# A change to a kernel

A Trainium2 kernel in Tile for eight cores. Each change is traced through the code before it is run; then its result is given, and at the end why.

## The inputs

From the reference program:

~~~python
D_MODEL = 1024
BATCH = 1
SEQ = 1024
DEPTH = 1
D_MIX = D_MODEL
HEAD_DIM = 64
ATTN_WIDTH = D_MIX // 2
CONV_WIDTH = D_MIX - ATTN_WIDTH
N_HEADS = ATTN_WIDTH // HEAD_DIM
N_KV_HEADS = 2
GQA_GROUP = N_HEADS // N_KV_HEADS
KV_WIDTH = N_KV_HEADS * HEAD_DIM
N_CONV_GROUPS = CONV_WIDTH // HEAD_DIM
WINDOW = 128
CONV_K = 3
IN_WIDTH = ATTN_WIDTH + 2 * KV_WIDTH + 3 * CONV_WIDTH
N_KEYS = 128
N_EXPERTS = N_KEYS * N_KEYS
PEER_HEADS = 8
PEER_TOPK = 16
D_KEY = 256
D_HALF = D_KEY // 2
PEER_CHUNK = 128
EPS = 1e-6
NEG = -1e30
kernel_name = "hybrid_swa_sink_shortconv_peer_adaln"
_drawn_inputs = setup_float32
def setup_float32(seed: int = 0) -> dict:
    key = jax.random.key(0)
    ks = jax.random.split(key, 20)
    D = D_MODEL
    f32 = jnp.float32
    return {
        "x": jax.random.normal(ks[0], (BATCH, SEQ, D), f32),
        "c": jax.random.normal(ks[1], (BATCH, D), f32),
        "w_ada": jax.random.normal(ks[2], (D, 6 * D), f32) * D ** -0.5,
        "b_ada": jax.random.normal(ks[3], (6 * D,), f32) * 0.02,
        "norm1_g": 1.0 + 0.02 * jax.random.normal(ks[4], (D,), f32),
        "w_in": jax.random.normal(ks[5], (D, IN_WIDTH), f32) * D ** -0.5,
        "b_in": jax.random.normal(ks[6], (IN_WIDTH,), f32) * 0.02,
        "attn_sinks": jax.random.normal(ks[7], (N_HEADS,), f32) * 0.5,
        "conv_w": jax.random.normal(ks[8], (CONV_K, CONV_WIDTH), f32) * CONV_K ** -0.5,
        "attn_out_g": 1.0 + 0.02 * jax.random.normal(ks[9], (ATTN_WIDTH,), f32),
        "conv_out_g": 1.0 + 0.02 * jax.random.normal(ks[10], (CONV_WIDTH,), f32),
        "w_out": jax.random.normal(ks[11], (D_MIX, D), f32) * D_MIX ** -0.5,
        "b_out": jax.random.normal(ks[12], (D,), f32) * 0.02,
        "norm2_g": 1.0 + 0.02 * jax.random.normal(ks[13], (D,), f32),
        "w_query": jax.random.normal(ks[14], (D, PEER_HEADS * D_KEY), f32) * D ** -0.5,
        "peer_keys1": jax.random.normal(ks[15], (PEER_HEADS, N_KEYS, D_HALF), f32) * D_HALF ** -0.5,
        "peer_keys2": jax.random.normal(ks[16], (PEER_HEADS, N_KEYS, D_HALF), f32) * D_HALF ** -0.5,
        "peer_u": jax.random.normal(ks[17], (N_EXPERTS, D), f32) * D ** -0.5,
        "peer_v": jax.random.normal(ks[18], (N_EXPERTS, D), f32) * PEER_HEADS ** -0.5,
        "final_g": 1.0 + 0.02 * jax.random.normal(ks[19], (D,), f32),
    }
def setup_float32(seed=0):
    import zlib
    import numpy as np
    out = dict(_drawn_inputs(seed))
    spreads = {}
    factors = {'norm1_g': 2.99,
     'b_in': 2.671,
     'attn_sinks': 173.701,
     'attn_out_g': 14.636,
     'conv_out_g': 14.258,
     'b_out': 10.459,
     'norm2_g': 10.682,
     'final_g': 21.519}
    for name, (base, spread) in spreads.items():
        noise = np.random.default_rng([zlib.crc32(name.encode()), seed]).standard_normal(out[name].shape)
        drawn = base * np.exp(spread * noise) if base else spread * noise
        out[name] = __import__('jax').numpy.asarray(drawn.astype(out[name].dtype))
    for name, factor in factors.items():
        out[name] = (out[name] * factor).astype(out[name].dtype)
    return out
def setup_inputs():
    return {k: jnp.asarray(v).astype(jnp.bfloat16) for k, v in setup_float32(0).items()}
~~~

## The kernel

This version passes the check below. Parts that the changes do not touch are left out, as marked.

~~~python
from concourse import mybir
import concourse.bass as bass
BF = mybir.dt.bfloat16
F16 = mybir.dt.float16
F32 = mybir.dt.float32
I32 = mybir.dt.int32
ALU = mybir.AluOpType
ACT = mybir.ActivationFunctionType
AX = mybir.AxisListType
C8 = ("core_a", "core_b", "hbm")
RG = [list(range(8))]
BIG = 1e30
# ... lines 13 to 20 left out
class DmaPacer:
    def __init__(self, tc, depth):
        self.tc, self.depth, self.past = tc, depth, []
    def __call__(self, eng, out, in_):
        d = eng.dma_start(out=out, in_=in_)
        if len(self.past) >= self.depth:
            self.tc.add_manual_dep(
# ... lines 28 to 30 left out
                reason="pace",
            )
        self.past.append(d)
        return d
def kernel(tc, ins, outs):
    nc = tc.nc
    out = outs[0]
    x = ins["x"]
    v, s, g, pe = nc.vector, nc.scalar, nc.gpsimd, nc.tensor
    with (
        tc.sbuf_pool(name="const", bufs=1) as cp,
        tc.sbuf_pool(name="big", bufs=1) as bp_,
        tc.psum_pool(name="ps", bufs=4) as pp,
        tc.manual_schedule(engines={mybir.EngineType.PE, mybir.EngineType.Activation, mybir.EngineType.DVE, mybir.EngineType.Pool, mybir.EngineType.SP}),
    ):
        def pbig(shape, dt=F32):
            return pp.tile(shape, dt, name="pbig", tag="pbig", bufs=4)
        K = 1024
# ... lines 49 to 59 stand in the diff
            ib0=188 * K, ib1=188 * K + 256, cand=188 * K + 512, cand2=190 * K + 128, t16c=191 * K + 768,
            lists=192 * K + 256, pa0=193 * K, pa1=193 * K + 512, pb0=194 * K, pb1=194 * K + 256, gv=194 * K + 512, lT=195 * K,
            y=181 * K, fjunk=185 * K, yo=187 * K,
        )
        class BP:
            def tile(self, shape, dt, name, bufs=1):
                return bp_.tile(shape, dt, name=name, tag=name, bufs=bufs, offset=OFF[name])
        bp = BP()
        def psm(shape, dt=F32):
            return pp.tile(shape, dt, name="psm", tag="psm", bufs=4)
        def pbig(shape, dt=F32):
            return pp.tile(shape, dt, name="pbig", tag="pbig", bufs=4)
# ... lines 72 to 80 left out
        s.dma_start(out=rows0[0:8, :], in_=ins["c"][0, :].rearrange("(k p) -> k p", p=128))
        s.dma_start(out=rows0[8:14, :], in_=ins["b_ada"][:].rearrange("(k p) -> k p", p=128))
# ... lines 83 to 87 left out
        pace = DmaPacer(tc, 3)
        wada = bp.tile([128, 8, 768], BF, name="wada")
        w_ada_v = ins["w_ada"].rearrange("(k p) n -> p k n", p=128)
        for q in range(4):
            pace(nc.sync, wada[:, 2 * q : 2 * q + 2, :], w_ada_v[:, 2 * q : 2 * q + 2, :])
        flag = cp.tile([128, 1], F32, name="flag")
        nc.sync.dma_start(out=flag[:], in_=ftab[:, bass.ds(pid, 1)])
        rows = cp.tile([62, 128], BF, name="rows")
        def vrow(r0, n, src):
# ... lines 97 to 105 stand in the diff
        vrow(34, 4, ins["attn_out_g"][:].rearrange("(k p) -> k p", p=128))
        vrow(38, 4, ins["conv_out_g"][:].rearrange("(k p) -> k p", p=128))
        vrow(42, 8, ins["b_out"][:].rearrange("(k p) -> k p", p=128))
        bv = cp.tile([1, 128], BF, name="bv")
        g.dma_start(out=bv[:], in_=b_in[640:768].rearrange("(o n) -> o n", o=1))
        sinks = cp.tile([128, 8], BF, name="sinks")
        g.dma_start(out=sinks[:], in_=ins["attn_sinks"][:].partition_broadcast(128))
        win = bp.tile([128, 8, 2304], BF, name="win")
# ... lines 114 to 147 stand in the diff
        for t_ in (idb, idh, idf):
            v.tensor_scalar(out=t_[:], in0=jmp[:], scalar1=0.0, scalar2=None, op0=ALU.is_equal)
        onesb = cp.tile([128, 128], BF, name="onesb")
        v.memset(onesb[:], 1.0)
        halfs = cp.tile([128, 128], BF, name="halfs")
        v.memset(halfs[:], 0.0)
        v.memset(halfs[0:64, 0:64], 1.0)
        v.memset(halfs[64:128, 64:128], 1.0)
        mask = cp.tile([128, 256], BF, name="mask")
        v.tensor_scalar(out=mask[:, 128:256], in0=jmp[:], scalar1=0.0, scalar2=BIG, op0=ALU.is_gt, op1=ALU.mult)
        v.tensor_scalar(out=mask[:, 0:128], in0=jmp[:], scalar1=0.0, scalar2=BIG, op0=ALU.is_le, op1=ALU.mult)
        def rsqrt(out, in_, n, r=slice(0, 128)):
            s.activation(out=out, in_=in_, func=ACT.Ln, scale=1.0 / n, bias=epst[r, 0:1])
            s.activation(out=out, in_=out, func=ACT.Exp, scale=-0.5)
        vp0 = psm([128, 14], BF)
        pe.transpose(vp0[:], rows0[:], idb[0:14, 0:14])
        vc0 = cp.tile([128, 14], F32, name="vc0")
        v.tensor_copy(out=vc0[:], in_=vp0[:])
        cc = vc0[:, 0:8]
        t1 = cp.tile([128, 8], F32, name="t1")
# ... lines 168 to 177 stand in the diff
        for i, xt in enumerate((xo, xp)):
            junk = bp.tile([128, 1024], BF, name="junk")
            s.activation(out=junk[:], in_=xt[:], func=ACT.Square, accum_out=ss[:, i : i + 1])
        rsqrt(rs[:], ss[:], 1024)
        for i, xt in enumerate((xo, xp)):
            xn = bp.tile([128, 1024], F16, name="xn", bufs=2)
            v.tensor_scalar(out=xn[:], in0=xt[:], scalar1=rs[:, i : i + 1], scalar2=None, op0=ALU.mult)
            xns.append(xn)
        hps = [pbig([128, 4, 256], F16) for _ in range(2)]
# ... lines 187 to 205 stand in the diff
            iotab = cp.tile([128, 128], BF, name="iotab")
            g.iota(iotab[:], pattern=[[1, 128]], base=0, channel_multiplier=0, allow_small_or_imprecise_dtypes=True)
            iotai = cp.tile([128, 4, 128], I32, name="iotai")
# ... lines 209 to 216 left out
            vps = psm([128, 62], BF)
            pe.transpose(vps[:], rows[:], idb[0:62, 0:62])
            vc = cp.tile([128, 62], F32, name="vc")
            v.tensor_copy(out=vc[:], in_=vps[:])
            fbig = cp.tile([128, 1], F32, name="fbig")
            v.tensor_scalar(out=fbig[:], in0=flag[:], scalar1=BIG, scalar2=None, op0=ALU.mult)
            fnot = cp.tile([128, 1], F32, name="fnot")
            v.tensor_scalar(out=fnot[:], in0=flag[:], scalar1=-1.0, scalar2=1.0, op0=ALU.mult, op1=ALU.add)
            v.tensor_scalar(out=mask[:, 0:128], in0=mask[:, 0:128], scalar1=fbig[:, 0:1], scalar2=None, op0=ALU.max)
            nsink = cp.tile([128, 8], F32, name="nsink")
            v.tensor_scalar(out=nsink[:], in0=sinks[:], scalar1=-1.0, scalar2=None, op0=ALU.mult)
            cc_.wait_inc(cc_.sems[0], inc, acquire=[ada[:]])
        adf = ada[:].rearrange("p a b -> p (a b)")
        gs1 = cp.tile([128, 8], F32, name="gs1")
        v.scalar_tensor_tensor(out=gs1[:], in0=adf[:, 8:16], scalar=1.0, in1=vc[:, 0:8], op0=ALU.add, op1=ALU.mult)
# ... lines 232 to 238 stand in the diff
        gb = cp.tile([128, 8], F32, name="gb")
        v.tensor_tensor(out=gb[:], in0=adf[:, 16:24], in1=vc[:, 42:50], op=ALU.mult)
        xT = bp.tile([128, 8, 128], F32, name="xT")
        for k in range(8):
            s.activation(out=xT[:, k, :], in_=xTps[:, k, :], func=ACT.Identity, bias=gb[:, k : k + 1])
# ... lines 244 to 266 stand in the diff
            vo = kvps[:, 256 + 128 * t : 384 + 128 * t]
            for k in range(8):
                pe.matmul(vo, lhsT=hT[:, k, 128 * t : 128 * t + 128], rhs=win[:, k, 640:768], start=(k == 0), stop=False)
            pe.matmul(vo, lhsT=onesb[0:1, :], rhs=bv[0:1, :], start=False, stop=True)
        vv = bp.tile([128, 2, 128], F16, name="vv")
        s.copy(out=vv[:], in_=kvps[:, 256:512].rearrange("p (t n) -> p t n", t=2))
        banks = []
        for c2 in range(2):
            for b in range(2):
                sp = pbig([128, 2, 256])
# ... lines 277 to 296 stand in the diff
        def conv_mm(c):
            cu = psm([128, 512])
            for i in range(2):
                w0 = 1280 + 512 * i + 128 * c
                for k in range(8):
                    pe.matmul(cu[:, 130 * i : 130 * i + 130], lhsT=win[:, k, w0 : w0 + 128], rhs=hT[:, k, 126:256], start=(k == 0), stop=(k == 7))
            for k in range(8):
                w0 = 768 + 128 * c
                pe.matmul(cu[:, 260:388], lhsT=win[:, k, w0 : w0 + 128], rhs=hT[:, k, 128:256], start=(k == 0), stop=(k == 7))
            return cu
        def conv_z(c, cu):
            cg = bp.tile([128, 130], F32, name="cg", bufs=2)
            s.activation(out=cg[:], in_=cu[:, 0:130], func=ACT.Identity, bias=vc[:, 26 + c : 27 + c])
            v.scalar_tensor_tensor(out=z[:, c, :], in0=cu[:, 130:260], scalar=vc[:, 30 + c : 31 + c], in1=cg[:], op0=ALU.add, op1=ALU.mult)
            v.tensor_scalar(out=z[:, c, 0:2], in0=z[:, c, 0:2], scalar1=fnot[:, 0:1], scalar2=None, op0=ALU.mult)
        def conv_taps(c, cu):
            for t in range(3):
                pe.matmul(cu[:, 0:128], lhsT=dgw[:, 4 * t + c, :], rhs=z[:, c, t : t + 128], start=(t == 0), stop=(t == 2))
        def conv_y(c, cu):
            bg = bp.tile([128, 130], F32, name="cg", bufs=2)
            s.activation(out=bg[:, 0:128], in_=cu[:, 260:388], func=ACT.Identity, bias=vc[:, 22 + c : 23 + c])
            v.tensor_tensor(out=yc[:, c, :], in0=cu[:, 0:128], in1=bg[:, 0:128], op=ALU.mult)
        def p_transpose(i):
            h0 = banks[i][0]
# ... lines 321 to 391 stand in the diff
        x1q = bp.tile([128, 8, 128], BF, name="x1q")
        for pb_ in range(4):
            mps = pbig([128, 2, 128])
            for dd in range(2):
                d = 2 * pb_ + dd
                for k in range(8):
                    pe.matmul(mps[:, dd, :], lhsT=wout[:, k, 128 * d : 128 * d + 128], rhs=mixT[:, k, :], start=(k == 0), stop=(k == 7))
            for dd in range(2):
# ... lines 400 to 408 stand in the diff
        for d in range(8):
            xr = bp.tile([128, 128], F32, name="xr", bufs=4)
            v.scalar_tensor_tensor(out=xr[:], in0=x1T[:, d, :], scalar=gs2[:, d : d + 1], in1=rsB[:], op0=ALU.mult, op1=ALU.mult)
            s.activation(out=h2T[:, d, :], in_=xr[:], func=ACT.Identity, bias=adf[:, 24 + d : 25 + d])
        vt = bp.tile([128, 16, 1024], BF, name="vt")
        pv_v = ins["peer_v"].rearrange("(k p) n -> p k n", p=128)
        for q in range(8):
            pace(nc.sync, vt[:, 2 * q : 2 * q + 2, :], pv_v[:, 2 * q : 2 * q + 2, :])
        hall = bp.tile([128, 8, 8, 128], F16, name="hall")
        hall_cc = tc.collective(replica_groups=RG, shared_outs=[hall[:]], sems=1)
        cc_ = hall_cc.__enter__()
# ... lines 420 to 458 stand in the diff
            for hh in range(4):
                w0 = (4 * hq + hh) * 256 + 128 * i
                for k in range(8):
                    pe.matmul(qp[:, hh, :], lhsT=wq[:, k, w0 : w0 + 128], rhs=h2T[:, k, :], start=(k == 0), stop=(k == 7))
            qr = bp.tile([128, 4, 128], F16, name="qr", bufs=2)
            s.copy(out=qr[:], in_=qp[:])
            return qr
        def score_group(hq, i, qr):
            sp = psm([128, 4, 128])
            for hh in range(4):
                pe.matmul(sp[:, hh, :], lhsT=qr[:, hh, :], rhs=keyT[:, i, 4 * hq + hh, :], start=True, stop=True)
            pk = bp.tile([128, 4, 128], F32, name="pk", bufs=2)
            v.scalar_tensor_tensor(
                out=pk[:].bitcast(I32), in0=sp[:].bitcast(I32), scalar=-128, in1=iotai[:],
                op0=ALU.bitwise_and, op1=ALU.bitwise_or,
            )
            pk2 = bp.tile([128, 4, 128], F32, name="pk2", bufs=2)
            hd = range(4)
            tt = [t16[i][:, 4 * hq + hh, :] for hh in hd]
            for hh in hd:
                v.max(out=tt[hh][:, 0:8], in_=pk[:, hh, :])
            for hh in hd:
# ... lines 481 to 494 stand in the diff
            v.tensor_scalar(out=vl[:].bitcast(I32), in0=t16[i][:].bitcast(I32), scalar1=-128, scalar2=None, op0=ALU.bitwise_and)
            ii = bp.tile([128, 8, 16], I32, name="ii%d" % i)
# ... lines 497 to 499 left out
            vals.append(vl)
            idx.append(ib)
        cand = bp.tile([128, 8, 50], F32, name="cand")
        o = 0
        for a in range(8):
            n = nb[a]
            v.tensor_tensor(
                out=cand[:, :, o : o + n], in0=vals[0][:, :, a : a + 1].to_broadcast([128, 8, n]),
                in1=vals[1][:, :, 0:n], op=ALU.add,
            )
            o += n
        v.tensor_tensor(
            out=cand[:, :, 42:50], in0=vals[0][:, :, 8:16], in1=vals[1][:, :, 0:1].to_broadcast([128, 8, 8]), op=ALU.add,
# ... lines 513 to 523 left out
        for i in range(2):
# ... lines 525 to 537 left out
            v.tensor_tensor(
                out=ohv, in0=ohv, in1=idx[i][:].unsqueeze(2).to_broadcast([128, 8, 16, 16]), op=ALU.mult,
# ... lines 540 to 560 stand in the diff
        v.tensor_copy(out=gm[:], in_=gv[:, :, 0:1])
        v.tensor_tensor(out=gv[:], in0=gv[:], in1=gm[:].to_broadcast([128, 8, 16]), op=ALU.subtract)
        s.activation(out=gv[:], in_=gv[:], func=ACT.Exp)
        gsum = cp.tile([128, 8], F32, name="gsum")
        v.tensor_reduce(out=gsum[:], in_=gv[:], axis=AX.X, op=ALU.add)
        v.reciprocal(out=gsum[:], in_=gsum[:])
        v.tensor_tensor(
# ... lines 568 to 573 stand in the diff
        lT = bp.tile([128, 3, 128], BF, name="lT")
        v.tensor_copy(out=lT[:], in_=lps[:])
        iota16 = bp.tile([128, 128, 16], BF, name="iota16")
        v.tensor_copy(out=iota16[:], in_=iotab[:].unsqueeze(2).to_broadcast([128, 128, 16]))
        wrecv = bp.tile([128, 8, 8, 16, 16], BF, name="wrecv")
        def one_hots(p):
            a1 = bp.tile([128, 128, 16], BF, name="a1", bufs=2)
            a2 = bp.tile([128, 128, 16], BF, name="a2", bufs=2)
            sel = [lT[:, i, 16 * p : 16 * p + 16].unsqueeze(1).to_broadcast([128, 128, 16]) for i in range(3)]
            v.tensor_tensor(out=a1[:], in0=sel[0], in1=iota16[:], op=ALU.is_equal)
            v.tensor_tensor(out=a2[:], in0=sel[1], in1=iota16[:], op=ALU.is_equal)
            v.tensor_tensor(out=a1[:], in0=sel[2], in1=a1[:], op=ALU.mult)
            return a1, a2
        ohs = []
        wincs = []
        with tc.collective(replica_groups=RG, shared_outs=[wrecv[:, p] for p in range(8)], sems=8) as cc_:
            def w_piece(p):
                a1, a2 = ohs[p]
                ws = bp.tile([128, 128, 16], BF, name="wsend", bufs=3)
                for t4 in range(4):
                    wp = psm([128, 4, 128])
                    for t in range(4):
                        tt = 4 * t4 + t
                        pe.matmul(wp[:, t, :], lhsT=a2[:, :, tt], rhs=a1[:, :, tt], start=True, stop=True)
                    s.copy(out=ws[:, :, 4 * t4 : 4 * t4 + 4], in_=wp[:].rearrange("p t i -> p i t"))
                wincs.append(cc_.remote_dma_broadcast_einops(
                    wrecv[:, p], ws[:], remote_sem=cc_.sems[p], rearrange="R p (S a) t -> S p R a t"))
            ohs.append(one_hots(0))
# ... lines 602 to 610 stand in the diff
        y = bp.tile([128, 1024], F32, name="y")
        fjunk = bp.tile([128, 1024], BF, name="fjunk")
# ... lines 613 to 615 left out
        ya = bp.tile([128, 8, 1024], BF, name="ya")
        x1f = x1[:].rearrange("p a b -> p (a b)")
# ... lines 618 to 624 stand in the diff
            )
            return gt
        rincs = {}
        sums = {}
        with tc.collective(
            replica_groups=RG, shared_outs=[recv[:, p] for p in range(8)] + [ya[32 * q : 32 * q + 32] for q in range(4)], sems=13,
        ) as cc_:
            def send(p, key, cs):
                rincs[key] = cc_.remote_dma_broadcast_einops(
                    recv[:, p, cs], prs[p][:, cs], remote_sem=cc_.sems[key], rearrange="R (S a) n -> S (R a) n")
            def mm2(p, gt):
                pr_ = bp.tile([128, 1024], BF, name="prin", bufs=3)
                prs[p] = pr_
                for hf in range(2):
                    op_ = pbig([128, 512])
                    for e in range(16):
                        pe.matmul(
                            op_[:], lhsT=gt[:, e].rearrange("p r t -> p (r t)"), rhs=vt[:, e, 512 * hf : 512 * hf + 512],
                            start=(e == 0), stop=(e == 15),
                        )
                    cs = slice(512 * hf, 512 * hf + 512)
# ... lines 646 to 650 left out
            def add_up(p):
                q = p // 2
                r = slice(32 * q, 32 * q + 32)
                if p % 2 == 0:
                    sums[q] = [psm([128, 512]) for _ in range(2)]
                if p < 7:
                    cc_.wait_inc(cc_.sems[p], rincs[p], acquire=[recv[:, p]])
                for hf in range(2):
                    cs = slice(512 * hf, 512 * hf + 512)
                    if p == 7:
                        cc_.wait_inc(cc_.sems[7 + hf], rincs[7 + hf], acquire=[recv[:, 7, cs]])
                    pe.matmul(sums[q][hf][r, :], lhsT=fold[:, p % 2, :], rhs=recv[:, p, cs], start=(p % 2 == 0), stop=(p % 2 == 1))
            def final(q):
                r = slice(32 * q, 32 * q + 32)
                for hf in range(2):
                    cs = slice(512 * hf, 512 * hf + 512)
                    v.tensor_tensor(out=y[r, cs], in0=sums[q][hf][r, :], in1=x1f[r, cs], op=ALU.add)
                    s.activation(out=fjunk[r, cs], in_=y[r, cs], func=ACT.Square, accum_out=fs[r, hf : hf + 1])
                v.tensor_tensor(out=fs[r, 0:1], in0=fs[r, 0:1], in1=fs[r, 1:2], op=ALU.add)
                rsqrt(fr[r], fs[r, 0:1], 1024, r)
                v.scalar_tensor_tensor(out=yo[r], in0=y[r], scalar=fr[r, 0:1], in1=fg[r], op0=ALU.mult, op1=ALU.mult)
                inc = cc_.remote_dma_broadcast_einops(ya[r], yo[r], remote_sem=cc_.sems[9 + q], repeat="R p n -> S p R n")
# ... lines 673 to 681 stand in the diff
                    if p % 2 == 0:
                        final(p // 2 - 1)
            add_up(7)
            final(3)
~~~

## The check

Each version is built for the chip and then run in the instruction-level simulator with its race detector on. The run must end, and the outputs must be finite and agree with the reference within bounds. A version can fail by a data race, a semaphore race, a deadlock, NaN or inf, wrong values, a read of memory that it has not written, or a refusal by the build. The simulator fills memory that was never written with NaN and refuses most reads of bytes that still belong to an earlier tile. Tile gives a tile its slot at its first write; tiles of one tag take their slots in the order in which the code first writes them, while other ready work may be reordered; a deadlock over slots is found when the kernel is built. The race detector takes semaphore waits and drains, with what follows from them, as order. Queue order serves between TensorE's matmuls and transposes, except in the row-tile case below; on another engine it does not order a compute instruction's write after an earlier compute instruction's read, whatever the distance. It also counts as data races, when nothing orders them, two engines on one PSUM bank and 32-partition quadrant, reads included; two matmuls from different row tiles of one tiling mode into one bank and quadrant; and two Pool instructions in which different Q7 cores both read or both write the same 16 partitions, the cores being counted from each operand's start partition. A wait on an engine's compute instruction covers its earlier compute instructions. Most reads of SBUF or PSUM bytes last written under another tensor's name are refused, padding included.

## Change 1, to the kernel above

~~~diff
--- before.py
+++ after.py
@@ -49,11 +49,11 @@
         OFF = dict(
             win=0, xo=36 * K, xp=38 * K, xn=40 * K, hT=44 * K, dgw=40 * K, hall=0, wrecv=16 * K, ya=0,
             wada=48 * K, wout=60 * K, cg=76 * K, z=77 * K + 128, ysq=79 * K + 256, junk=76 * K, vt=48 * K,
-            wq=81 * K, gt=81 * K, prin=89 * K, recv=95 * K, iota16=89 * K, a1=93 * K, a2=101 * K,
+            wq=81 * K, gt=81 * K, prin=149 * K, recv=95 * K, iota16=89 * K, a1=93 * K, a2=101 * K,
             ug=113 * K,
-            unat=149 * K, wsend=149 * K,
+            unat=149 * K, unatb=48 * K, keysn=36 * K, wsend=149 * K,
             x1T=161 * K, h2T=165 * K, keyT=167 * K, fg=171 * K,
-            xT=173 * K, x1=173 * K, dg=177 * K, pr=177 * K, pT=181 * K, qT=185 * K, kT=186 * K, kT2=196 * K, vv=186 * K + 512, mixT=187 * K,
+            xT=173 * K, x1=173 * K, dg=177 * K, pr=177 * K, pT=181 * K, qT=185 * K, kT=186 * K, vv=186 * K + 512, mixT=187 * K,
             osq=189 * K, on=191 * K, yc=192 * K, yr=194 * K, x1q=177 * K, xr=179 * K,
             qr=36 * K, pk=38 * K, pk2=42 * K, oh0=181 * K, oh1=177 * K,
             t16_0=185 * K, t16_1=185 * K + 512, vl0=186 * K, vl1=186 * K + 512, ii0=187 * K, ii1=187 * K + 512,
@@ -97,9 +97,9 @@
             g.dma_start(out=rows[r0 : r0 + n, :], in_=src)
         b_in = ins["b_in"]
         vrow(0, 8, ins["norm1_g"][:].rearrange("(k p) -> k p", p=128))
-        vrow(16, 5, b_in[0:640].rearrange("(k p) -> k p", p=128))
-        for b in range(2):
-            g.dma_start(out=rows[21:22, 64 * b : 64 * b + 64], in_=b_in[576 - 64 * b : 640 - 64 * b].rearrange("(o n) -> o n", o=1))
+        g.dma_start(
+            out=rows[16:20, :].rearrange("c (g e) -> c g e", g=2), in_=b_in[0:512].rearrange("(g c e) -> c g e", g=2, c=4))
+        vrow(20, 2, b_in[512:768].rearrange("(k p) -> k p", p=128))
         vrow(22, 12, b_in[768:2304].rearrange("(k p) -> k p", p=128))
         vrow(50, 12, ins["conv_w"].rearrange("t (k p) -> (t k) p", p=128))
         vrow(8, 8, ins["norm2_g"][:].rearrange("(k p) -> k p", p=128))
@@ -114,34 +114,16 @@
         w_in_v = ins["w_in"].rearrange("(k p) n -> p k n", p=128)
         for q in range(4):
             pace(nc.sync, win[:, 2 * q : 2 * q + 2, 0:768], w_in_v[:, 2 * q : 2 * q + 2, 0:768])
-        for k in range(8):
-            pace(nc.sync, win[:, k, 768:2304], w_in_v[:, k, 768:2304])
+        for h in range(2):
+            for kh in range(2):
+                ks = slice(4 * kh, 4 * kh + 4)
+                for gi in range(3):
+                    cs = slice(768 + 512 * gi + 256 * h, 1024 + 512 * gi + 256 * h)
+                    pace(nc.sync, win[:, ks, cs], w_in_v[:, ks, cs])
         wout = bp.tile([128, 8, 1024], BF, name="wout")
         w_out_v = ins["w_out"].rearrange("(k p) n -> p k n", p=128)
         for q in range(4):
             pace(nc.sync, wout[:, 2 * q : 2 * q + 2, :], w_out_v[:, 2 * q : 2 * q + 2, :])
-        keys = []
-        kn = bp.tile([128, 2, 8, 128], BF, name="unat", bufs=3)
-        for nm in ("peer_keys1", "peer_keys2"):
-            kt = kn[:, len(keys)]
-            pace(nc.sync, kt, ins[nm].rearrange("h n d -> n h d"))
-            keys.append(kt)
-        u_v = ins["peer_u"].rearrange("(k p) n -> p k n", p=128)
-        unat = []
-        def load_u(q):
-            ut = bp.tile([128, 2, 1024], BF, name="unat", bufs=3)
-            pace(nc.sync, ut[:], u_v[:, 2 * q : 2 * q + 2, :])
-            unat.append(ut)
-        for q in range(2):
-            load_u(q)
-        wq = bp.tile([128, 8, 2048], BF, name="wq")
-        w_q_v = ins["w_query"].rearrange("(k p) n -> p k n", p=128)
-        for q in range(8):
-            pace(nc.sync, wq[:, :, 256 * q : 256 * q + 256], w_q_v[:, :, 256 * q : 256 * q + 256])
-        for q in range(2, 8):
-            load_u(q)
-        fg = bp.tile([128, 1024], BF, name="fg")
-        pace(nc.sync, fg[:], ins["final_g"][:].partition_broadcast(128))
         idb = cp.tile([128, 128], BF, name="idb")
         idh = cp.tile([128, 128], F16, name="idh")
         idf = cp.tile([128, 128], F32, name="idf")
@@ -168,10 +150,8 @@
         s.activation(out=t1[:], in_=cc, func=ACT.Exp, scale=-1.0)
         v.tensor_scalar(out=t1[:], in0=t1[:], scalar1=1.0, scalar2=None, op0=ALU.add)
         v.reciprocal(out=t1[:], in_=t1[:])
-        v.tensor_tensor(out=t1[:], in0=t1[:], in1=cc, op=ALU.mult)
-        sil = cp.tile([128, 8, 2], BF, name="sil")
-        v.tensor_copy(out=sil[:, :, 0], in_=t1[:])
-        v.tensor_tensor(out=sil[:, :, 1], in0=t1[:], in1=sil[:, :, 0], op=ALU.subtract)
+        sil = cp.tile([128, 8], F16, name="sil")
+        v.tensor_tensor(out=sil[:], in0=t1[:], in1=cc, op=ALU.mult)
         ss = cp.tile([128, 2], F32, name="ss")
         rs = cp.tile([128, 2], F32, name="rs")
         xns = []
@@ -187,19 +167,21 @@
         for i, xn in enumerate(xns):
             for k in range(8):
                 pe.transpose(hps[k // 4][:, k % 4, 128 * (1 - i) : 256 - 128 * i], xn[:, 128 * k : 128 * k + 128], idh[:])
-        xTps = psm([128, 8, 128], BF)
+        xTps = pbig([128, 8, 128], BF)
         for k in range(8):
             pe.transpose(xTps[:, k, :], xo[:, 128 * k : 128 * k + 128], idb[:])
-        aps = psm([128, 6, 2])
+        aps = psm([128, 6])
         for j in range(6):
             for k in range(8):
                 pe.matmul(
-                    aps[:, j, :], lhsT=wada[:, k, 128 * j : 128 * j + 128], rhs=sil[:, k, :],
+                    aps[:, j : j + 1], lhsT=wada[:, k, 128 * j : 128 * j + 128], rhs=sil[:, k : k + 1],
                     start=(k == 0), stop=(k == 7),
                 )
+        warm = pbig([128, 512])
+        for _ in range(8):
+            pe.matmul(warm[:], lhsT=idh[:], rhs=xns[0][:, 0:512], start=True, stop=True)
         amine = cp.tile([128, 6], F32, name="amine")
-        v.tensor_tensor(out=amine[:], in0=aps[:, :, 0], in1=vc0[:, 8:14], op=ALU.add)
-        v.tensor_tensor(out=amine[:], in0=aps[:, :, 1], in1=amine[:], op=ALU.add)
+        v.tensor_tensor(out=amine[:], in0=aps[:], in1=vc0[:, 8:14], op=ALU.add)
         ada = cp.tile([128, 8, 6], F32, name="ada")
         with tc.collective(replica_groups=RG, shared_outs=[ada[:]], sems=1) as cc_:
             inc = cc_.remote_dma_broadcast_einops(ada[:], amine[:], remote_sem=cc_.sems[0], repeat="R p k -> S p R k")
@@ -232,7 +214,7 @@
         hT = bp.tile([128, 8, 256], F16, name="hT")
         for k in range(8):
             src = hps[k // 4][:, k % 4, :]
-            if k in (1, 4, 6):
+            if k >= 4:
                 s.activation(out=hT[:, k, :], in_=src, func=ACT.Identity, scale=gs1[:, k : k + 1], bias=adf[:, k : k + 1])
             else:
                 v.tensor_scalar(out=hT[:, k, :], in0=src, scalar1=gs1[:, k : k + 1], scalar2=adf[:, k : k + 1], op0=ALU.mult, op1=ALU.add)
@@ -244,23 +226,38 @@
         dgw = bp.tile([128, 12, 128], F16, name="dgw")
         for i in range(12):
             v.tensor_scalar(out=dgw[:, i, :], in0=idh[:], scalar1=vc[:, 50 + i : 51 + i], scalar2=None, op0=ALU.mult)
+        keysn = bp.tile([128, 2, 8, 128], BF, name="keysn")
+        for i, nm in enumerate(("peer_keys1", "peer_keys2")):
+            pace(nc.sync, keysn[:, i], ins[nm].rearrange("h n d -> n h d"))
+        keys = [keysn[:, 0], keysn[:, 1]]
+        nwq = [0]
+        u_v = ins["peer_u"].rearrange("(k p) n -> p k n", p=128)
+        unat = []
+        wq = bp.tile([128, 8, 2048], BF, name="wq")
+        w_q_v = ins["w_query"].rearrange("(k p) n -> p k n", p=128)
+        def load_u(q):
+            ut = bp.tile([128, 2, 1024], BF, name="unatb" if 3 <= q < 6 else "unat", bufs=3)
+            pace(nc.sync, ut[:], u_v[:, 2 * q : 2 * q + 2, :])
+            unat.append(ut)
+        def load_wq(q):
+            pace(nc.sync, wq[:, :, 256 * q : 256 * q + 256], w_q_v[:, :, 256 * q : 256 * q + 256])
+        for kind in "uuwwwwuuwwwwuuuu":
+            (load_u if kind == "u" else load_wq)(len(unat) if kind == "u" else nwq[0])
+            nwq[0] += kind == "w"
+        fg = bp.tile([128, 1024], BF, name="fg")
+        pace(nc.sync, fg[:], ins["final_g"][:].partition_broadcast(128))
         kvps = psm([128, 512])
         for k in range(8):
             pe.matmul(kvps[:, 0:256], lhsT=win[:, k, 512:640], rhs=hT[:, k, :], start=(k == 0), stop=(k == 7))
-        kps2 = psm([128, 256])
-        for b in range(2):
-            for k in range(8):
-                pe.matmul(kps2[64 * b : 64 * b + 64, :], lhsT=win[:, k, 576 - 64 * b : 640 - 64 * b], rhs=hT[:, k, :], start=(k == 0), stop=(k == 7))
         kT = bp.tile([128, 256], F16, name="kT")
         s.activation(out=kT[:], in_=kvps[:, 0:256], func=ACT.Identity, bias=vc[:, 20:21])
-        kT2 = bp.tile([128, 256], F16, name="kT2")
-        s.activation(out=kT2[:], in_=kps2[:], func=ACT.Identity, bias=vc[:, 21:22])
         qps = psm([128, 4, 128])
         qT = bp.tile([128, 4, 128], F16, name="qT")
         for c in range(4):
             for k in range(8):
-                w = win[:, k, 128 * c : 128 * c + 128]
-                pe.matmul(qps[:, c, :], lhsT=w, rhs=hT[:, k, 128:256], start=(k == 0), stop=(k == 7))
+                for b in range(2):
+                    w = win[:, k, 256 * b + 64 * c : 256 * b + 64 * c + 64]
+                    pe.matmul(qps[64 * b : 64 * b + 64, c, :], lhsT=w, rhs=hT[:, k, 128:256], start=(k == 0), stop=(k == 7))
         for c in range(4):
             v.tensor_scalar(out=qT[:, c, :], in0=qps[:, c, :], scalar1=vc[:, 16 + c : 17 + c], scalar2=-0.125, op0=ALU.add, op1=ALU.mult)
         for t in range(2):
@@ -277,20 +274,20 @@
                 hd = slice(64 * b, 64 * b + 64)
                 for cc2 in range(2):
                     c = 2 * c2 + cc2
-                    pe.matmul(sp[:, cc2, :], lhsT=qT[hd, c, :], rhs=(kT if b == c2 else kT2)[hd, :], start=True, stop=False)
+                    pe.matmul(sp[:, cc2, :], lhsT=qT[hd, c, :], rhs=kT[hd, :], start=True, stop=False)
                     pe.matmul(sp[:, cc2, :], lhsT=idb[:], rhs=mask[:], start=False, stop=True)
-                banks.append((4 * c2 + b, sp))
+                banks.append((4 * b + 2 * c2, sp))
         den = cp.tile([128, 8], F32, name="den")
         sk = cp.tile([128, 8], F32, name="sk")
         pr = bp.tile([128, 8, 256], BF, name="pr")
         pT = bp.tile([128, 8, 2, 128], BF, name="pT")
         negm = cp.tile([128, 8], F32, name="negm")
         for i, (h0, sp) in enumerate(banks):
-            hs = slice(h0, h0 + 3, 2)
+            hs = slice(h0, h0 + 2)
             v.tensor_reduce(out=negm[:, hs], in_=sp[:], axis=AX.X, op=ALU.min)
             v.tensor_tensor(out=negm[:, hs], in0=negm[:, hs], in1=nsink[:, hs], op=ALU.min)
             for j in range(2):
-                h = h0 + 2 * j
+                h = h0 + j
                 s.activation(out=pr[:, h, :], in_=sp[:, j, :], func=ACT.Exp, scale=-1.0, bias=negm[:, h : h + 1], accum_out=den[:, h : h + 1])
         yc = bp.tile([128, 4, 128], F32, name="yc")
         z = bp.tile([128, 4, 130], F16, name="z")
@@ -321,71 +318,87 @@
             tp = pbig([128, 2, 2, 128], BF)
             for j in range(2):
                 for jj in range(2):
-                    pe.transpose(tp[:, j, jj, :], pr[:, h0 + 2 * j, 128 * jj : 128 * jj + 128], idb[:])
-            v.tensor_copy(out=pT[:, h0 : h0 + 3 : 2], in_=tp[:])
+                    pe.transpose(tp[:, j, jj, :], pr[:, h0 + j, 128 * jj : 128 * jj + 128], idb[:])
+            v.tensor_copy(out=pT[:, h0 : h0 + 2], in_=tp[:])
+        def pair_norm(pr2):
+            c0 = 2 * pr2
+            ysq = bp.tile([128, 2, 128], BF, name="ysq", bufs=2)
+            s.activation(out=ysq[:], in_=yc[:, c0 : c0 + 2, :], func=ACT.Square)
+            yss = psm([128, 256])
+            pe.matmul(yss[:], lhsT=halfs[:], rhs=ysq[:].rearrange("p a b -> p (a b)"), start=True, stop=True)
+            return yss
+        def pair_out(pr2, yss):
+            c0 = 2 * pr2
+            yrv = yr[:, c0 : c0 + 2, :].rearrange("p a b -> p (a b)")
+            rsqrt(yrv, yss[:], 64)
+            for c in (c0, c0 + 1):
+                v.scalar_tensor_tensor(out=mixT[:, 4 + c, :], in0=yc[:, c, :], scalar=vc[:, 38 + c : 39 + c], in1=yr[:, c, :], op0=ALU.mult, op1=ALU.mult)
+        yr = bp.tile([128, 4, 128], F32, name="yr")
         cus = {}
+        cus[0] = conv_mm(0)
         p_transpose(0)
         p_transpose(1)
-        cus[0] = conv_mm(0)
         conv_z(0, cus[0])
+        cus[1] = conv_mm(1)
         p_transpose(2)
         p_transpose(3)
         ops_ = psm([128, 8, 64])
         for h0, _ in banks:
             for j in range(2):
-                h = h0 + 2 * j
+                h = h0 + j
                 for jj in range(2):
                     pe.matmul(ops_[:, h, :], lhsT=pT[:, h, jj, :], rhs=vv[:, jj, 64 * (h // 4) : 64 * (h // 4) + 64], start=(jj == 0), stop=(jj == 1))
+        conv_z(1, cus[1])
+        conv_taps(0, cus[0])
         v.tensor_tensor(out=sk[:], in0=sinks[:], in1=negm[:], op=ALU.add)
         s.activation(out=sk[:], in_=sk[:], func=ACT.Exp)
         osq = bp.tile([128, 8, 64], F32, name="osq")
         s.activation(out=osq[:], in_=ops_[:], func=ACT.Square)
-        conv_taps(0, cus[0])
-        cus[1] = conv_mm(1)
+        cus[2] = conv_mm(2)
+        conv_taps(1, cus[1])
         v.tensor_tensor(out=den[:], in0=den[:], in1=sk[:], op=ALU.add)
+        conv_y(0, cus[0])
         rden = cp.tile([128, 8], F32, name="rden")
         v.reciprocal(out=rden[:], in_=den[:])
-        conv_y(0, cus[0])
         oss = cp.tile([128, 8], F32, name="oss")
         v.tensor_reduce(out=oss[:], in_=osq[:], axis=AX.X, op=ALU.add)
-        conv_z(1, cus[1])
         v.tensor_tensor(out=oss[:], in0=oss[:], in1=rden[:], op=ALU.mult)
+        conv_y(1, cus[1])
         v.tensor_tensor(out=oss[:], in0=oss[:], in1=rden[:], op=ALU.mult)
+        conv_z(2, cus[2])
         fac = cp.tile([128, 8], F32, name="fac")
         rsqrt(fac[:], oss[:], 64)
-        cus[2] = conv_mm(2)
-        conv_taps(1, cus[1])
+        cus[3] = conv_mm(3)
+        conv_taps(2, cus[2])
         v.tensor_tensor(out=fac[:], in0=fac[:], in1=rden[:], op=ALU.mult)
         on = bp.tile([128, 512], F16, name="on")
         v.tensor_tensor(
             out=on[:].rearrange("p (h e) -> p h e", h=8), in0=ops_[:],
             in1=fac[:].unsqueeze(2).to_broadcast([128, 8, 64]), op=ALU.mult,
         )
-        conv_y(1, cus[1])
-        conv_z(2, cus[2])
-        cus[3] = conv_mm(3)
+        mixT = bp.tile([128, 8, 128], F16, name="mixT")
+        conv_z(3, cus[3])
+        conv_y(2, cus[2])
+        conv_taps(3, cus[3])
+        yss0 = pair_norm(0)
         onT = psm([128, 4, 128], F16)
         for c in range(4):
             pe.transpose(onT[:, c, :], on[:, 128 * c : 128 * c + 128], idh[:])
-        conv_taps(2, cus[2])
-        conv_z(3, cus[3])
-        mixT = bp.tile([128, 8, 128], F16, name="mixT")
+        conv_y(3, cus[3])
+        yss1 = pair_norm(1)
         for c in range(4):
-            if c % 2:
-                s.mul(mixT[:, c, :], onT[:, c, :], vc[:, 34 + c : 35 + c])
-            else:
-                v.tensor_scalar(out=mixT[:, c, :], in0=onT[:, c, :], scalar1=vc[:, 34 + c : 35 + c], scalar2=None, op0=ALU.mult)
-        conv_y(2, cus[2])
-        conv_taps(3, cus[3])
-        conv_y(3, cus[3])
-        ysq = bp.tile([128, 4, 128], BF, name="ysq")
-        s.activation(out=ysq[:], in_=yc[:], func=ACT.Square)
-        yss = psm([128, 512])
-        pe.matmul(yss[:], lhsT=halfs[:], rhs=ysq[:].rearrange("p a b -> p (a b)"), start=True, stop=True)
-        yr = bp.tile([128, 4, 128], F32, name="yr")
-        rsqrt(yr[:].rearrange("p a b -> p (a b)"), yss[:], 64)
-        for c in range(4):
-            v.scalar_tensor_tensor(out=mixT[:, 4 + c, :], in0=yc[:, c, :], scalar=vc[:, 38 + c : 39 + c], in1=yr[:, c, :], op0=ALU.mult, op1=ALU.mult)
+            v.tensor_scalar(out=mixT[:, c, :], in0=onT[:, c, :], scalar1=vc[:, 34 + c : 35 + c], scalar2=None, op0=ALU.mult)
+        pair_out(0, yss0)
+        pair_out(1, yss1)
+        ug = bp.tile([128, 18, 1024], BF, name="ug")
+        uT = [ug[:, e + 2, :].rearrange("p (k f) -> p k f", k=8) for e in range(16)]
+        def u_transpose(e):
+            tp = psm([128, 8, 128], BF)
+            for k in range(8):
+                pe.transpose(tp[:, k, :], unat[e // 2][:, e % 2, 128 * k : 128 * k + 128], idb[:])
+            s.copy(out=uT[e], in_=tp[:])
+        for e in range(2):
+            u_transpose(e)
         gs2 = cp.tile([128, 8], F32, name="gs2")
         v.scalar_tensor_tensor(out=gs2[:], in0=adf[:, 32:40], scalar=1.0, in1=vc[:, 8:16], op0=ALU.add, op1=ALU.mult)
         x1T = bp.tile([128, 8, 128], F32, name="x1T")
@@ -400,9 +413,20 @@
                 d = 2 * pb_ + dd
                 v.scalar_tensor_tensor(out=x1T[:, d, :], in0=mps[:, dd, :], scalar=adf[:, 16 + d : 17 + d], in1=xT[:, d, :], op0=ALU.mult, op1=ALU.add)
             s.activation(out=x1q[:, 2 * pb_ : 2 * pb_ + 2, :], in_=x1T[:, 2 * pb_ : 2 * pb_ + 2, :], func=ACT.Square)
+        keyT = bp.tile([128, 2, 8, 128], BF, name="keyT")
+        kps = []
+        def key_transpose(i):
+            tp = pbig([128, 8, 128], BF)
+            for h in range(8):
+                pe.transpose(tp[:, h, :], keys[i][:, h, :], idb[:])
+            kps.append(tp)
+        key_transpose(0)
         ssp = psm([128, 128])
         for d in range(8):
             pe.matmul(ssp[:], lhsT=onesb[:], rhs=x1q[:, d, :], start=(d == 0), stop=(d == 7))
+        key_transpose(1)
+        for i in range(2):
+            v.tensor_copy(out=keyT[:, i], in_=kps[i][:])
         rsB = cp.tile([128, 128], F32, name="rsB")
         rsqrt(rsB[:], ssp[:], 1024)
         h2T = bp.tile([128, 8, 128], F16, name="h2T")
@@ -420,39 +444,12 @@
         hall_inc = cc_.remote_dma_broadcast_einops(hall[:], h2T[:], remote_sem=cc_.sems[0], repeat="R p k t -> S p R k t")
         cc_.wait_inc(cc_.sems[0], hall_inc, acquire=[hall[:]])
         hall_cc.__exit__(None, None, None)
-        dg = bp.tile([128, 8, 128], F16, name="dg")
-        for d in range(8):
-            v.tensor_scalar(out=dg[:, d, :], in0=idh[:], scalar1=adf[:, 40 + d : 41 + d], scalar2=None, op0=ALU.mult)
-        g2 = cp.tile([128, 1024], F16, name="g2")
-        for hf in range(2):
-            tp = pbig([128, 512])
-            pe.matmul(tp[:], lhsT=onesb[:], rhs=dg[:, 4 * hf : 4 * hf + 4, :].rearrange("p a b -> p (a b)"), start=True, stop=True)
-            s.copy(out=g2[:, 512 * hf : 512 * hf + 512], in_=tp[:])
-        fold = cp.tile([128, 2, 32], BF, name="fold")
-        v.memset(fold[:], 0.0)
-        with nc.allow_low_precision(reason="one nonzero term"):
-            for i in range(2):
-                v.tensor_reduce(
-                    out=fold[:, i, 16 * i : 16 * i + 16], in_=idf[:].rearrange("p (r t) -> p t r", r=8), axis=AX.X, op=ALU.add)
         x1 = bp.tile([128, 8, 128], F32, name="x1")
-        keyT = bp.tile([128, 2, 8, 128], BF, name="keyT")
         for hf in range(2):
             tp = pbig([128, 4, 128])
             for dd in range(4):
                 pe.transpose(tp[:, dd, :], x1T[:, 4 * hf + dd, :], idf[:])
             s.copy(out=x1[:, 4 * hf : 4 * hf + 4, :], in_=tp[:])
-        for i in range(2):
-            tp = pbig([128, 8, 128], BF)
-            for h in range(8):
-                pe.transpose(tp[:, h, :], keys[i][:, h, :], idb[:])
-            s.copy(out=keyT[:, i], in_=tp[:])
-        ug = bp.tile([128, 18, 1024], BF, name="ug")
-        uT = [ug[:, e + 2, :].rearrange("p (k f) -> p k f", k=8) for e in range(16)]
-        def u_transpose(e):
-            tp = pbig([128, 8, 128], BF)
-            for k in range(8):
-                pe.transpose(tp[:, k, :], unat[e // 2][:, e % 2, 128 * k : 128 * k + 128], idb[:])
-            s.copy(out=uT[e], in_=tp[:])
         t16 = [bp.tile([128, 8, 16], F32, name="t16_%d" % i) for i in range(2)]
         def q_group(hq, i):
             qp = psm([128, 4, 128])
@@ -481,14 +478,43 @@
                 v.match_replace(out=pk2[:, hh, :], in_to_replace=tt[hh][:, 0:8], in_values=pk[:, hh, :], imm_value=-3e38)
             for hh in hd:
                 v.max(out=tt[hh][:, 8:16], in_=pk2[:, hh, :])
-        groups = [(0, 0), (0, 1), (1, 0), (1, 1)]
-        qrs = []
-        for n, (hq, i) in enumerate(groups):
-            qrs.append(q_group(hq, i))
-            u_transpose(n)
-            if n:
-                score_group(*groups[n - 1], qrs[n - 1])
-        score_group(*groups[3], qrs[3])
+        gel = ug[:, 0:16, :]
+        def a_block(e):
+            for hf in range(2):
+                ap_ = pbig([128, 512])
+                for k in range(8):
+                    pe.matmul(
+                        ap_[:], lhsT=uT[e][:, k, :], rhs=hall[:, 4 * hf : 4 * hf + 4, k, :],
+                        start=(k == 0), stop=(k == 7),
+                    )
+                s.activation(out=gel[:, e, 512 * hf : 512 * hf + 512], in_=ap_[:], func=ACT.Gelu)
+        qr0 = q_group(0, 0)
+        u_transpose(2)
+        qr1 = q_group(0, 1)
+        score_group(0, 0, qr0)
+        u_transpose(3)
+        score_group(0, 1, qr1)
+        dg = bp.tile([128, 8, 128], F16, name="dg")
+        for d in range(8):
+            v.tensor_scalar(out=dg[:, d, :], in0=idh[:], scalar1=adf[:, 40 + d : 41 + d], scalar2=None, op0=ALU.mult)
+        g2 = cp.tile([128, 1024], F16, name="g2")
+        for hf in range(2):
+            tp = pbig([128, 512])
+            pe.matmul(tp[:], lhsT=onesb[:], rhs=dg[:, 4 * hf : 4 * hf + 4, :].rearrange("p a b -> p (a b)"), start=True, stop=True)
+            s.copy(out=g2[:, 512 * hf : 512 * hf + 512], in_=tp[:])
+        fold = cp.tile([128, 2, 32], BF, name="fold")
+        v.memset(fold[:], 0.0)
+        with nc.allow_low_precision(reason="one nonzero term"):
+            for i in range(2):
+                v.tensor_reduce(
+                    out=fold[:, i, 16 * i : 16 * i + 16], in_=idf[:].rearrange("p (r t) -> p t r", r=8), axis=AX.X, op=ALU.add)
+        a_block(0)
+        qr0 = q_group(1, 0)
+        u_transpose(4)
+        qr1 = q_group(1, 1)
+        score_group(1, 0, qr0)
+        u_transpose(5)
+        score_group(1, 1, qr1)
         vals, idx = [], []
         for i in range(2):
             vl = bp.tile([128, 8, 16], F32, name="vl%d" % i)
@@ -540,21 +566,11 @@
             )
             with nc.allow_low_precision(reason="one nonzero term"):
                 v.tensor_reduce(out=lists[:, i, :], in_=oh[:], axis=AX.X, op=ALU.add)
-        gel = ug[:, 0:16, :]
-        def a_block(e):
-            for hf in range(2):
-                ap_ = pbig([128, 512])
-                for k in range(8):
-                    pe.matmul(
-                        ap_[:], lhsT=uT[e][:, k, :], rhs=hall[:, 4 * hf : 4 * hf + 4, k, :],
-                        start=(k == 0), stop=(k == 7),
-                    )
-                s.activation(out=gel[:, e, 512 * hf : 512 * hf + 512], in_=ap_[:], func=ACT.Gelu)
-        FIRST = 9
-        for e in range(FIRST):
+        FIRST = 8
+        for e in range(1, 6):
             a_block(e)
-            for n in range(4 + 2 * e, min(6 + 2 * e, 16)):
-                u_transpose(n)
+            u_transpose(4 + 2 * e)
+            u_transpose(5 + 2 * e)
         gv = bp.tile([128, 8, 16], F32, name="gv")
         v.tensor_scalar(out=gv[:].bitcast(I32), in0=t16c[:].bitcast(I32), scalar1=-256, scalar2=None, op0=ALU.bitwise_and)
         gm = cp.tile([128, 8, 1], F32, name="gm")
@@ -568,6 +584,8 @@
             out=lists[:, 2, :].rearrange("p (h k) -> p h k", h=8), in0=gv[:],
             in1=gsum[:].unsqueeze(2).to_broadcast([128, 8, 16]), op=ALU.mult,
         )
+        for e in range(6, FIRST):
+            a_block(e)
         lps = psm([128, 3, 128], BF)
         for i in range(3):
             pe.transpose(lps[:, i, :], lists[:, i, :], idb[:])
@@ -602,9 +620,9 @@
             for e in range(FIRST, 16):
                 a_block(e)
                 p = e - FIRST
-                ohs.append(one_hots(p + 1))
+                if p < 7:
+                    ohs.append(one_hots(p + 1))
                 w_piece(p)
-            w_piece(7)
             for p in range(8):
                 cc_.wait_inc(cc_.sems[p], wincs[p], acquire=[wrecv[:, p]])
         recv = bp.tile([128, 8, 1024], BF, name="recv")
@@ -618,7 +636,7 @@
         s.preload_act_table_set("natural_log_exp_and_others")
         out_v = out[0].rearrange("(r p) n -> p r n", p=128)
         def gate_mul(p):
-            gt = bp.tile([128, 16, 8, 16], BF, name="gt", bufs=2)
+            gt = bp.tile([128, 16, 8, 16], BF, name="gt", bufs=3)
             v.tensor_tensor(
                 out=gt[:], in0=gel.rearrange("p e (r t) -> p e r t", r=8)[:, :, :, 16 * p : 16 * p + 16],
                 in1=wrecv[:, p].rearrange("p r a t -> p a r t"), op=ALU.mult,
@@ -673,9 +691,10 @@
                 cc_.wait_inc(cc_.sems[9 + q], inc, acquire=[ya[r]])
                 nc.sync.dma_start(out=out_v[r], in_=ya[r])
             prs = {}
-            gts = [gate_mul(0)]
+            gts = [gate_mul(0), gate_mul(1)]
             for p in range(8):
-                gts.append(gate_mul(p + 1) if p < 7 else None)
+                if p < 6:
+                    gts.append(gate_mul(p + 2))
                 mm2(p, gts[p])
                 if p:
                     add_up(p - 1)
~~~

### Trace

1. Hunks in order.
 - OFF: `prin` moves to 149K; `unatb=48K` and `keysn=36K` are new; `kT2` goes.
 - Bias rows 16..21 are reloaded in another head order.
 - The `win` load is split into column blocks; the key, u, wq and fg loads move later.
 - `sil` becomes one F16 column; `aps` is [128,6]; `xTps` moves to tag pbig; a `warm` tile is added.
 - hT's engine split; the load block with `kind in "uuww..."`; the q projection in two column halves; score banks renumbered.
 - Conv reordered; `ysq`, `yss` in pairs; u_transpose and key_transpose moved, u_transpose now in tag psm.
 - Groups interleaved with `a_block(0)`; `FIRST = 8`; `gt` bufs=3 and two gates ahead.

2. Head layout. `rows[16:20, :]` takes `b_in[0:512]` as "(g c e) -> c g e", so row 16+c holds b_in[256g+64c+e] at column 64g+e. The q matmul writes `qps[64 * b : 64 * b + 64, c, :]` from columns 256b+64c: head 4b+c. Bias and data agree. For kv, `win[:, k, 512:640]` puts kv head b on partitions 64b, and head 4b+c belongs to kv head b. The score operands `qT[hd, c, :]` and `kT[hd, :]` start on the same partitions, so kT2 is not needed. Bank (c2,b) holds heads 4b+2c2 and the next: h0 = 0, 4, 2, 6, all eight heads. `hs = slice(h0, h0 + 2)`, `pr[:, h0 + j...]`, `pT[:, h0 : h0 + 2]` and `vv` at h // 4 match.

3. Rows. Rows 16..19, then `vrow(20, 2, b_in[512:768])` gives 20 (k bias) and 21; 22..33 conv, 34..49, 50..61, 0..15. All 62 are written before `pe.transpose(vps[:], rows[:], ...)`.

4. Do the interleaved q groups for b=0 and b=1 clear each other's bits? Both have start at k=0 in one bank. The Trainium skill's PSUM page says a first matmul clears the bank only over the quadrants it writes, and that groups in different quadrants are independent. b=0 writes quadrants 0-1, b=1 quadrants 2-3. K is 128 in both, so there is no row-tile conflict. The next c starts after c's groups have stopped, in other columns.

5. adaLN. `sil` F16 [128,8] is the rhs beside a bf16 `wada`; bf16 with F16 is already paired in win/hT. Output column j has its own complete group. `aps[:]` [128,6] meets `vc0[:, 8:14]`. The hi/lo pair is replaced by 11 significant bits; the error is about 2^-12 relative per term, no coarser than hT or h2T in F16. A flipped expert choice near a tie is conceivable, but small.

6. Slots of pbig (4): hps0, hps1, xTps, warm. warm reads `xns[0]` and idh, both written; nothing reads warm, so it is released after its eight matmuls. sp0 can take that slot; sp1..3 need hps or xTps freed by the hT and xT operations, which precede them and depend on no later PE work. The p_transpose tiles need sp freed by the Exp lines, earlier. mps x4, then key_transpose(0) needs mps 0, freed by the x1T line. kps are freed by `v.tensor_copy(out=keyT[:, i]...)` before the x1 transposes. No cycle.

7. Slots of psm (4): vp0, aps, vps end early. kvps, qps, cus0, cus1 fill four; ops_ needs kvps or qps, freed by vv and qT earlier. Then cus0, cus1, ops_, cus2 live; cus3 needs cus0, freed by `conv_y(0, cus[0])`, which stands before `conv_mm(3)` and rests on `conv_taps(0)`, also earlier on PE. yss0 takes cus1's slot (conv_y(1)); onT takes ops_'s or cus2's; yss1 another. u_transpose(0) and (1) need cus3, onT or a yss, each read by lines already issued. Tag cg: tiles go z0, z1, y0, y1, z2, z3, y2, y3; each needs the tile two before, whose DVE reader is earlier. Closed.

8. conv_taps overwrites `cu[:, 0:128]`: for c=0, 1, 2, 3 conv_z(c) stands before conv_taps(c), and conv_y(c) after it. pair_norm(0) reads yc 0..1 after conv_y(1); pair_norm(1) follows conv_y(3).

9. win split: gi 0..2, h 0..1 gives 768+512gi+256h, width 256: 768..2304 whole, both k halves. The load string has eight u and eight w; indices run 0..7 each.

10. keysn 36..40K lies over xo and xp, whose last readers (Square, xn, xTps) precede; qr and pk overwrite it after the key transposes. wrecv, 16..48K, comes far later. unatb 48..60K lies on wada (12K), last read by aps.

11. The new access worth most doubt: vt is 48..80K and its load stands before u_transpose(6..11), which read unatb tiles u3..u5. Does vt destroy them? vt's slot comes at its first write and must wait for the release of tiles in those bytes, a release that depends on all accessors. Could that wait cycle? SP order: u6 waits for transposes 0,1; u7 for 2,3; then fg; vt's pieces 0, 1 and 2 fall on u3, u4 and u5, read by transposes 6..11. Those run in `for e in range(1, 6)`: 6,7; 8,9; 10,11. They need only u3..u5 and a_block's hall, and h2T's wq is loaded before u6 finishes. vt is first read in mm2. In the version before, u7 in tag unat likewise held SP until u_transpose(9), past the hall wait, so the exchange does not hang on SP's later loads. The remaining premise is that releases are honoured between tags with overlapping offsets as within one tag; wsend over unat shows overlaps are handled, though there in code order.

12. ug: uT[e] is row e+2, gel[e] row e. a_block(0) writes row 0. a_block(1) then transposes 6,7 into rows 8,9; middle e=3: rows 12,13; last e=5: 14,15 into rows 16,17. a_block(e) writes row e only after a_block(e-2) read it. Every uT[e] is written before a_block(e): 0..5 before the loop, the rest ahead by three or more.

13. qr bufs=2: the third q_group needs score_group(0,0) done, which precedes it; the fourth needs score_group(0,1). u_transpose shares psm with qp and sp; each is freed by an ACT copy or the DVE pk, in the same order.

14. dg at 177..179K is written after x1q's reader ssp, and before oh1. g2 and fold are written well before the last phase uses them.

15. w pieces: e=8..15 gives p=0..7; ohs gets 0, then p+1 up to 7. Eight wincs meet eight waits; no trip is missing without `w_piece(7)`.

16. Tail: gts holds 0,1, then 2..7 at p=0..5. gt is 4 KiB, three slots 81..93K, the third over iota16, whose last use is one_hots(7). gate_mul(3) waits for mm2(0), already issued. prin 149..155K lies over wsend, whose sends end before; recv at 95K is untouched. Lines 646-650, the evacuation, are left out.

17. Weighing: layout, slots and indices close. The riskiest access is vt's load over unatb, closed by release-based slots plus the loop line `u_transpose(4 + 2 * e)`, which depends on nothing after vt. Lesser doubt goes to the single F16 sil. The forecast is a pass; a failure would most likely be a read of bytes renamed vt, or a build deadlock there.

Verdict before the run: it passes the check (chance of passing: 80 in 100).

### Result

The version passed the check.

## Why change 1 passed

A near version deadlocked:

~~~text
concourse.bass_interp.DeadlockException: Deadlock detected!
Tile x1T_777 (needed by I-796, InstTensorScalarPtr from kernel.py::414) is waiting for a slot of tag 'x1T' (without tag= or offset=, a tile's tag is its name) of pool 'big' (bufs=1); live tiles on the bytes of that tag's free slots: keysn_355.
Tile pbig_860 (needed by I-861, InstMatmult from kernel.py::421) is waiting for a slot of tag 'pbig' (without tag= or offset=, a tile's tag is its name) of pool 'ps' (bufs=4); all of that tag's slots are held by pbig_779, pbig_799, pbig_819, pbig_839.
[cut]
~~~

From that version to this one:

~~~diff
--- before.py
+++ after.py
@@ -52,5 +52,5 @@
             wq=81 * K, gt=81 * K, prin=149 * K, recv=95 * K, iota16=89 * K, a1=93 * K, a2=101 * K,
             ug=113 * K,
-            unat=149 * K, unatb=48 * K, keysn=161 * K, wsend=149 * K,
+            unat=149 * K, unatb=48 * K, keysn=36 * K, wsend=149 * K,
             x1T=161 * K, h2T=165 * K, keyT=167 * K, fg=171 * K,
             xT=173 * K, x1=173 * K, dg=177 * K, pr=177 * K, pT=181 * K, qT=185 * K, kT=186 * K, vv=186 * K + 512, mixT=187 * K,
~~~

The place nearest to breaking is keysn's offset. `key_transpose` stands after the four `mps` groups, so keysn must stay live past the first write of x1T.

keysn is 2·8·128·2 B = 4 KiB per partition, as is x1T (8·128·4 B). In the near version both lay at 161–165 KiB. The message names the first wait: x1T_777, at the `v.scalar_tensor_tensor` that writes it, waits for keysn_355. keysn is released only after the key transposes. The first of them, I-861, waits for pbig_860, while `bufs=4` is filled by four held tiles. Those are the `mps` tiles, which are freed only by the x1T writes. This closes the cycle.

`keysn=36 * K` breaks it. The bytes 36–40 KiB belong earlier to xo, last read by the transposes into `xTps`, and to xp, last read by the `xn` line, and later to qr and pk, first written after both `key_transpose` calls. x1T then waits for nothing that follows it, mps tiles are freed, and the transposes get slots.

The rule, from the message: a tile waits for live tiles on its bytes, whatever their tag, and a cycle of slot waits fails the build. The near version gave no program, so nothing could reach a chip. This version passed in the simulator; on a chip it is not run.

The trace in hindsight. Steps 6 and 10 decided it. Step 10 puts keysn on xo and xp and says "qr and pk overwrite it after the key transposes". Step 6 has "key_transpose(0) needs mps 0, freed by the x1T line", which is half of the near version's cycle. The two were not joined, so the danger of keysn under x1T was not stated, and step 17 ranked vt over unatb as the riskiest access instead.

Step 11's premise on overlapping tags was a guess; the message shows that x1T waits for keysn across tags, and the pass settles the vt load. Step 5's doubt about single F16 sil is settled for these inputs. Step 16 rested partly on left-out lines.

To carry over. When a tile gets a new offset or its last reader moves, list each other tile whose first write on the same bytes stands before that reader. Then check whether the reader needs a PSUM slot that only that writer frees.
